# A change to a kernel

A Trainium2 kernel in Tile for eight cores. Each change is traced through the code before it is run; then its result is given, and at the end why.

## The inputs

From the reference program:

~~~python
D_MODEL = 1024
BATCH = 1
SEQ = 256
DEPTH = 2
CHUNK = 64
HEAD_DIM = 64
SWA_HEADS = 8
SWA_KV_HEADS = 2
SWA_WINDOW = 128
WINDOW_CHUNKS = SWA_WINDOW // CHUNK
NUM_BUCKETS = 32
MAX_DISTANCE = 128
GLA_HEADS = 4
GLA_DK = 64
GLA_DV = 128
GLA_GATE_RANK = 16
GLA_GATE_TAU = 16.0
CONV_CH = 512
CONV_K = 3
BRANCH_WIDTH = 512
N_BRANCH = 3
MEM_LEN = 256
X_HEADS = 4
X_HEAD_DIM = D_MODEL // X_HEADS
DENSE_FF = 2816
N_EXPERTS = 8
TOP_K = 2
EXPERT_FF = 3584
MOE_BLOCK = 128
N_DENSE = (DEPTH + 1) // 2
N_MOE = DEPTH // 2
LN_EPS = 1e-5
DEEPNORM_ALPHA = (2 * DEPTH) ** 0.25
DEEPNORM_BETA = (8 * DEPTH) ** -0.25
IN_SPLITS = [SWA_HEADS * HEAD_DIM, SWA_KV_HEADS * HEAD_DIM, SWA_KV_HEADS * HEAD_DIM,
             GLA_HEADS * GLA_DK, GLA_HEADS * GLA_DK, GLA_HEADS * GLA_DV, GLA_HEADS * GLA_DV, GLA_GATE_RANK,
             CONV_CH, CONV_CH, CONV_CH,
             N_BRANCH * D_MODEL]
D_IN = sum(IN_SPLITS)
kernel_name = 'hybrid_gated_swa_gla_conv_moe_deepnorm'
~~~

The reference program's inputs, by name, type and shape, before any split over the cores:

~~~text
x: bfloat16 [1, 256, 1024]
mem: bfloat16 [1, 256, 1024]
w_in: bfloat16 [2, 1024, 6928]
b_merge: bfloat16 [2, 3, 1024]
attn_sink: bfloat16 [2, 8]
rel_bias: bfloat16 [32, 8]
w_alpha2: bfloat16 [2, 16, 256]
b_alpha2: bfloat16 [2, 256]
gla_gain: bfloat16 [2, 512]
conv_w: bfloat16 [2, 3, 512]
w_branch: bfloat16 [2, 3, 512, 1024]
w_out: bfloat16 [2, 1024, 1024]
ln1_g: bfloat16 [2, 1024]
ln1_b: bfloat16 [2, 1024]
w_xq: bfloat16 [2, 1024, 1024]
w_xkv: bfloat16 [2, 1024, 2048]
w_xo: bfloat16 [2, 1024, 1024]
ln2_g: bfloat16 [2, 1024]
ln2_b: bfloat16 [2, 1024]
w_ff_gu: bfloat16 [1, 1024, 5632]
w_ff_d: bfloat16 [1, 2816, 1024]
w_router: bfloat16 [1, 1024, 8]
b_router: bfloat16 [1, 8]
w_e_gu: bfloat16 [1, 8, 1024, 7168]
w_e_d: bfloat16 [1, 8, 3584, 1024]
ln3_g: bfloat16 [2, 1024]
ln3_b: bfloat16 [2, 1024]
~~~

## The kernel

This version passes the check below. Parts that the changes do not touch are left out, as marked.

~~~python
import numpy as np
import ml_dtypes
import concourse.bass as bass
from concourse import mybir
BF = mybir.dt.bfloat16
F32 = mybir.dt.float32
F32R = mybir.dt.float32r
AF = mybir.ActivationFunctionType
OP = mybir.AluOpType
AX = mybir.AxisListType
MESH = ("core_a", "core_b", "hbm")
ALLG = [list(range(8))]
ALPHA = float(4 ** 0.25)
EPS = 1e-5
NB = 88
KO = (0, 2, 4, 6, 1, 3, 5, 7)
PACE = 100
DBG = None
def input_shard_spec():
    return {
        "b_merge": (None, None, MESH),
        "attn_sink": (None, MESH),
        "rel_bias": (None, MESH),
        "w_alpha2": (None, None, ("core_a", "core_b")),
        "b_alpha2": (None, ("core_a", "core_b")),
        "gla_gain": (None, MESH),
        "conv_w": (None, None, MESH),
        "w_branch": (None, None, None, MESH),
        "w_xq": (None, None, ("core_a", "core_b")),
        "w_xo": (None, ("core_a", "core_b"), "hbm"),
        "w_ff_d": (None, MESH, None),
        "w_e_gu": (None, MESH, None, None),
        "w_e_d": (None, MESH, None, None),
    }
def _bucket_onehot():
    rel = np.arange(-127, 64)
    nb, max_exact = 16, 8
    ret = (rel > 0).astype(np.int32) * nb
    n = np.abs(rel)
    large = max_exact + (np.log(np.maximum(n, 1) / max_exact) / np.log(128 / max_exact)
                         * (nb - max_exact)).astype(np.int32)
    large = np.minimum(large, nb - 1)
    b = ret + np.where(n < max_exact, n, large)
    oh = np.zeros((32, 192), np.float32)
    oh[b, np.arange(191)] = 1.0
    return oh
def kernel(tc, ins, outs):
    nc = tc.nc
    V, S, G, T, D = nc.vector, nc.scalar, nc.gpsimd, nc.tensor, nc.sync
    out = outs[0]
    dbg = DBG
    def mm(o, l, r, start, stop, pos=None):
        T.matmul(o, lhsT=l, rhs=r, start=start, stop=stop, tile_position=pos)
    def act(o, i, f, bias=0.0, scale=1.0, acc=None):
        S.activation(o, i, f, bias=bias, scale=scale, accum_out=acc)
    def stt(o, a, s, b, op0, op1, acc=None):
        V.scalar_tensor_tensor(o, a, s, b, op0, op1, accum_out=acc)
# ... lines 58 to 64 left out
    c_iota = np.tile(np.arange(1, 129, dtype=np.float32)[None], (128, 1))
# ... lines 66 to 75 left out
    c_f32 = np.concatenate([c_bones, c_lt, c_rep, c_ident, c_all], 1)
    d_bf = nc.inline_tensor(c_bf, name="cbf")
    d_f32 = nc.inline_tensor(c_f32, name="cf32")
    d_oh = nc.inline_tensor(_bucket_onehot().astype(ml_dtypes.bfloat16), name="coh")
    d_line = nc.dram_tensor("biasline", [64 * 192 + 64], BF)
    pid = D.partition_id()
    with tc.sbuf_pool(name="R1", bufs=1) as R1, \
            tc.sbuf_pool(name="R2", bufs=1) as R2, \
            tc.sbuf_pool(name="R3", bufs=1) as R3, \
            tc.sbuf_pool(name="sb", bufs=1) as sb, \
            tc.psum_pool(name="ps", bufs=8) as pp, \
            tc.manual_schedule(engines={mybir.EngineType.PE, mybir.EngineType.SP}):
        def ps(dtype=F32):
            return pp.tile([128, 512 if dtype == F32 else 1024], dtype, name="bank", tag="bank")
        def st(shape, dtype, name, tag=None, bufs=1):
            return sb.tile(shape, dtype, name=name, tag=tag or name, bufs=bufs)
        cnts = {}
        tbo = {}
        tbn = [5 * 16384]
        def tb(shape, dtype, key, at=None):
            n = int(np.prod(shape[1:])) * (2 if dtype == BF else 4)
            n = (n + 31) // 32 * 32
            if key not in tbo:
                if at is not None:
                    tbo[key] = tbo[at]
                else:
                    tbo[key] = tbn[0]
                    tbn[0] += n
                    assert tbn[0] <= 7 * 16384, (key, tbn[0])
            cnts[key] = cnts.get(key, -1) + 1
            return R1.tile(shape, dtype, name=f"{key}_{cnts[key]}", offset=tbo[key])
        d3o = {}
        d3n = [45056]
        def d3(shape, dtype, key, at=None):
            n = int(np.prod(shape[1:])) * (2 if dtype == BF else 4)
            if key not in d3o and at is not None:
                d3o[key] = d3o[at]
            if key not in d3o:
                d3o[key] = d3n[0]
                d3n[0] += n
                assert d3n[0] <= 56832, (key, d3n[0])
            cnts[key] = cnts.get(key, -1) + 1
            return R2.tile(shape, dtype, name=f"{key}_{cnts[key]}", offset=d3o[key])
        S.preload_act_table_set("natural_log_exp_and_others")
        for key, n in (("rc", 4096), ("rab", 4096), ("wbr", 2048), ("wbc", 2048), ("wfd2", 2048)):
            tbo[key] = tbn[0]
            tbn[0] += n
        cbf = st([128, 1088], BF, "cbf")
        cf = st([128, 520], F32, "cf")
        S.dma_start(out=cbf[:, 0:128], in_=d_bf[:, 0:128])
        ident, Umat, U128, Hm, Om, ones64 = (cbf[:, 0:128], cbf[:, 128:256], cbf[:, 256:384], cbf[:, 384:512],
                                             cbf[:, 512:640], cbf[:, 640:704])
        bones, ltm, rep, identf, allm = (cf[:, 0:128], cf[:, 128:256], cf[:, 256:384],
                                                 cf[:, 384:512], cf[:, 512:520])
        iota1 = cbf[:, 704:704 + NB]
        Esel = [cbf[:, 832:960], cbf[:, 960:1088]]
        xtok = R1.tile([128, 2, 1024], BF, name="xtok", offset=0)
        for tt in range(2):
            S.dma_start(out=xtok[:, tt, :], in_=ins["x"][0, tt * 128:(tt + 1) * 128, :])
        S.dma_start(out=cbf[:, 128:1088], in_=d_bf[:, 128:1088])
        xg = st([128, 256], BF, "xg")
        rb = st([32, 1], BF, "rb")
        oh = st([32, 192], BF, "oh")
        with nc.allow_non_contiguous_dma(reason="tiny parameter vectors"):
            S.dma_start(out=rb[:], in_=ins["rel_bias"][:, :])
        S.dma_start(out=oh[:], in_=d_oh[:, :])
        def ldw(o, i):
            D.dma_start(out=o, in_=i)
            D.nop(cycle_cnt=PACE)
        def load_win(l):
            W = R3.tile([128, 8, 1104], BF, name=f"win{l}", offset=0)
            src = ins["w_in"][l]
            def ld(c0, n, off):
                kk = 8 if n == 16 or (l == 0 and n == 64) else 4 if n == 64 or l == 0 else 2
                for k in range(0, 8, kk):
                    D.dma_start(out=W[:, k:k + kk, c0:c0 + n], in_=src[k * 128:(k + kk) * 128, bass.ds(off, n)].rearrange("(k p) c -> p k c", p=128))
# ... lines 152 to 172 left out
        def load_small(name, shape, src, eng=None):
            t = st(shape, BF, name)
            (eng or G).dma_start(out=t[:], in_=src)
            small[name] = t
            return t
        with nc.allow_non_contiguous_dma(reason="tiny parameter vectors"):
            wa = st([32, 2, 64], BF, "wa")
            G.dma_start(out=wa[0:16, :, :], in_=ins["w_alpha2"][:, :, :].rearrange("l r c -> r l c"))
# ... lines 181 to 183 left out
            sk = load_small("sk", [128, 2], ins["attn_sink"][:, :].rearrange("l o -> (o l)").partition_broadcast(128))
        def load_ln(idx, eng):
            t = st([128, 2, 256], BF, f"lnc{idx}", tag="lnc", bufs=2)
            for j, nm in enumerate(("g", "b")):
                src = ins[f"ln{idx % 3 + 1}_{nm}"][idx // 3].rearrange("(g c) -> g c", g=4)
                eng.dma_start(out=t[:, j, :], in_=src.unsqueeze(1).to_broadcast([4, 32, 256]))
            return t
        wr = st([128, 8, 8], BF, "wr")
        brt = st([32, 8], BF, "brt")
        bm = st([128, 2, 3], BF, "bm")
        with nc.allow_non_contiguous_dma(reason="tiny parameter vectors"):
            D.dma_start(out=bm[:], in_=ins["b_merge"][:, :, :].rearrange("l i p -> p l i"))
            D.dma_start(out=wr[:], in_=ins["w_router"][0].rearrange("(k p) e -> p k e", p=128))
# ... lines 197 to 203 left out
        V.memset(epst[:], EPS)
        onet = st([128, 1], F32, "onet")
        V.memset(onet[:], 1.0)
        xr = st([128, 8, 2, 4, 32], BF, "xr0", tag="xr")
        for tt in range(2):
            tp = ps(BF)
            for kt in range(8):
                T.transpose(tp[:, kt * 128:kt * 128 + 128], xtok[:, tt, kt * 128:kt * 128 + 128], ident)
            for g in range(4):
                for h in range(2):
                    src = tp[:, (2 * g + h) * 128:(2 * g + h) * 128 + 128].rearrange("p (r t) -> p r t", t=32)
                    (V.tensor_copy if (g + h) % 2 else S.copy)(xr[:, tt * 4:tt * 4 + 4, h, g, :], src)
        rbb = st([32, 64], BF, "rbb")
        V.tensor_copy(rbb[:], rb[:].to_broadcast([32, 64]))
        bl = ps()
        mm(bl[0:64, 0:192], rbb[:], oh[:], True, True)
        line = tb([64, 192], BF, "line", at="rab")
        V.tensor_copy(line[:], bl[0:64, 0:192])
        dl = d_line[:]
        S.dma_start(out=dl[0:64 * 192].rearrange("(p c) -> p c", p=64), in_=line[:])
        bias = R2.tile([128, 2, 128], BF, name="bias", offset=56832)
        biasb = tb([64, 128], BF, "biasb", at="wbc")
        skew = dl[63:63 + 64 * 191].rearrange("(p c) -> p c", c=191)[:, 0:128]
        S.dma_start(out=biasb[:], in_=skew)
        for h in range(2):
            for c in range(2):
                V.tensor_copy(bias[64 * h:64 * h + 64, c, :], biasb[:])
        V.memset(bias[0:64, 0, 0:64], -1e30)
        def load_wbr(l):
            t = tb([128, 8, 128], BF, "wbr")
            tcw = tb([64, 8, 128], BF, "wbc")
            for i in range(3):
                dst = t[64 * i:64 * i + 64, :, :] if i < 2 else tcw[:]
                for r in range(0, 8, 4):
                    D.dma_start(out=dst[:, r:r + 4, :],
                                in_=ins["w_branch"][l, i, r * 64:r * 64 + 256].rearrange("(r p) c -> p r c", p=64))
            return t, tcw
        def load_wout(l):
            t = R2.tile([128, 8, 1024], BF, name=f"wout{l}", offset=l * 16384)
            for k in range(8):
                for h in range(2):
                    ldw(t[:, k, h * 512:h * 512 + 512], ins["w_out"][l, k * 128:k * 128 + 128, h * 512:h * 512 + 512])
            return t
        GU6 = 3 * 16384
        GU4 = 4 * 16384
        def fold_load(l):
            wk = R1.tile([128, 8, 256], BF, name=f"wk{l}", offset=GU6)
            wv = R1.tile([128, 8, 256], BF, name=f"wv{l}", offset=GU6 + 4096)
            wq = R1.tile([128, 8, 256], BF, name=f"wq{l}", offset=GU6 + 8192)
            wo = R1.tile([128, 2, 512], BF, name=f"wo{l}", offset=GU6 + 12288)
# ... lines 254 to 256 left out
                            in_=ins["w_xkv"][l, k4 * 256:k4 * 256 + 256, bass.ds(p2 * 256, 256)].rearrange("(k p) c -> p k c", p=128))
            for k4 in range(4):
                D.dma_start(out=wq[:, k4 * 2:k4 * 2 + 2, :],
                            in_=ins["w_xq"][l, k4 * 256:k4 * 256 + 256, :].rearrange("(k p) c -> p k c", p=128))
            for k4 in range(4):
                D.dma_start(out=wv[:, k4 * 2:k4 * 2 + 2, :],
                            in_=ins["w_xkv"][l, k4 * 256:k4 * 256 + 256, bass.ds(p2 * 256 + 1024, 256)].rearrange("(k p) c -> p k c", p=128))
            for k in range(2):
                D.dma_start(out=wo[:, k, :], in_=ins["w_xo"][l, k * 128:k * 128 + 128, :])
            return wk, wv, wq, wo
        memT = R1.tile([128, 8, 256], BF, name="memT", offset=GU4)
        def mem_load():
            t = tb([128, 2, 1024], BF, "memt", at="rc")
            for h in range(2):
                D.dma_start(out=t[:, h, :], in_=ins["mem"][0, h * 128:h * 128 + 128, :])
            return t
        def mem_T(memt):
            for h in range(2):
                tp = ps(BF)
                for kt in range(8):
                    T.transpose(tp[:, kt * 128:kt * 128 + 128], memt[:, h, kt * 128:kt * 128 + 128], ident)
                (V.tensor_copy if h else S.copy)(memT[:, :, h * 128:h * 128 + 128], tp[:].rearrange("p (k m) -> p k m", k=8))
        def fold_tiles(l):
            o0 = GU4 + 4096
            kT = R1.tile([128, 2, 256], BF, name=f"kT{l}", offset=o0)
            vT = R1.tile([128, 2, 256], BF, name=f"vT{l}", offset=o0 + 1024)
            wqT = R1.tile([128, 2, 1024], BF, name=f"wqT{l}", offset=o0 + 2048)
            A = R2.tile([128, 8, 256], BF, name=f"A{l}", offset=32768 + l * 6144)
            B = R2.tile([128, 2, 512], BF, name=f"B{l}", offset=32768 + 4096 + l * 6144)
            return kT, vT, wqT, A, B
        def fold_kv(w, dst):
            b = ps()
            for db in range(2):
                for kt in range(8):
                    mm(b[:, db * 256:db * 256 + 256], w[:, kt, db * 128:db * 128 + 128], memT[:, kt, :], kt == 0, kt == 7)
            S.copy(dst[:].rearrange("p d m -> p (d m)"), b[:])
        def fold_qT(wq, wqT):
            for db in range(2):
                tq = ps(BF)
                for kt in range(8):
                    T.transpose(tq[:, kt * 128:kt * 128 + 128], wq[:, kt, db * 128:db * 128 + 128], ident)
                (V.tensor_copy if db else S.copy)(wqT[:, db, :], tq[:])
        def fold_A(A, wqT, kT):
            for hh in range(4):
                a = ps()
                for k in range(2):
                    kt = hh * 2 + k
                    for db in range(2):
                        mm(a[:, k * 256:k * 256 + 256], wqT[:, db, kt * 128:kt * 128 + 128], kT[:, db, :], db == 0, db == 1)
                (V.tensor_copy if hh % 2 else S.copy)(A[:, hh * 2:hh * 2 + 2, :].rearrange("p k m -> p (k m)"), a[:])
        def fold_B(B, vT, wo):
            for mh in range(2):
                a = ps()
                for db in range(2):
                    mm(a[:], vT[:, db, mh * 128:mh * 128 + 128], wo[:, db, :], db == 0, db == 1)
                (V.tensor_copy if mh else S.copy)(B[:, mh, :], a[:])
        def allgather(dst, src):
            with tc.collective(replica_groups=ALLG, shared_outs=[dst], sems=1) as cc:
                inc = cc.remote_dma_broadcast_einops(dst, src, remote_sem=cc.sems[0], repeat="R p f -> S p R f")
                cc.wait_inc(cc.sems[0], inc, acquire=[dst])
        def alltoall(dst, src, pat):
            with tc.collective(replica_groups=ALLG, shared_outs=[dst], sems=1) as cc:
                inc = cc.remote_dma_broadcast_einops(dst, src, remote_sem=cc.sems[0], rearrange=pat)
                cc.wait_inc(cc.sems[0], inc, acquire=[dst])
        def layer_norm(hps, xres, idx, need_f32=True):
            lnc = lncs[idx]
            r = st([128, 256], F32, "lr")
            stats = st([128, 2], F32, "lstats")
            stt(r[:], xres, ALPHA, hps, OP.mult, OP.add, acc=stats[:, 0:1])
            p = ps()
            act(p[:, 256:512], r[:], AF.Square, acc=stats[:, 1:2])
            mm(p[:, 0:2], bones, stats[:], True, True)
            nv = st([128, 1], F32, "lnv")
            V.tensor_scalar(nv[:], p[:, 0:1], p[:, 0:1], p[:, 1:2], OP.mult, OP.subtract)
            lg = st([128, 1], F32, "llg")
            act(lg[:], nv[:], AF.Ln, bias=epst[:], scale=-1.0)
            rs = st([128, 1], F32, "lrs")
            act(rs[:], lg[:], AF.Exp, scale=-0.5)
            t = st([128, 256], F32, "lt")
            stt(t[:], r[:], p[:, 0:1], lnc[:, 0, :], OP.subtract, OP.mult)
            xb = st([128, 256], BF, "xb")
            stt(xb[:], t[:], rs[:], lnc[:, 1, :], OP.mult, OP.add)
            xf = None
            if need_f32:
                xf = st([128, 256], F32, "xf", bufs=2)
                stt(xf[:], t[:], rs[:], lnc[:, 1, :], OP.mult, OP.add)
            if idx + 2 < 6:
                lncs[idx + 2] = load_ln(idx + 2, D)
            return xb, xf
        def transpose2(xb):
            tp = ps(BF)
            for h in range(2):
                T.transpose(tp[:, h * 128:h * 128 + 128], xb[:, h * 128:h * 128 + 128], ident)
            xT = st([128, 256], BF, "xT")
            S.copy(xT[:, 0:128], tp[:, 0:128])
            V.tensor_copy(xT[:, 128:256], tp[:, 128:256])
            return xT
        def sum8_psum(recv):
            p = ps()
            for r in range(8):
                mm(p[:, 0:256], ident, recv[:, r, :], r == 0, r == 7)
            return p
        def mixer(l, xr, W):
            def xk(kt):
                g, h = kt // 2, kt % 2
                return xr[:, :, h, g, :]
            def chm(c0, n):
                p = ps()
                for kt in KO:
                    mm(p[0:n, 0:256], W[:, kt, c0:c0 + n], xk(kt), kt == 0, kt == 7)
                return p
            p3 = chm(384, 80)
            blr = tb([32, 256], BF, "blr")
            V.memset(blr[:], 1.0)
            V.tensor_copy(blr[0:16, :], p3[64:80, 0:256])
            p0 = chm(0, 128)
            q = tb([64, 256], BF, "q")
            kp = tb([64, 320], BF, "kp")
            V.memset(kp[:, 0:64], 0.0)
            V.tensor_copy(q[:], p0[0:64, 0:256])
            S.copy(kp[:, 64:320], p0[64:128, 0:256])
            pz = ps()
            for tt in range(2):
                mm(pz[:, tt * 64:tt * 64 + 64], blr[0:17, tt * 128:tt * 128 + 128], wa[0:17, l, :], True, True)
            az = tb([128, 128], F32, "az")
            mz = tb([128, 128], F32, "mz")
            V.tensor_scalar(mz[:], pz[:, 0:128], 0.0, 2.0, OP.min, OP.mult)
            V.tensor_tensor(az[:], mz[:], pz[:, 0:128], OP.subtract)
            act(az[:], az[:], AF.Exp)
            act(az[:], az[:], AF.Ln, bias=onet[:])
            la = tb([128, 2, 64], BF, "la")
            stt(la[:].rearrange("p a b -> p (a b)"), mz[:], 0.5, az[:], OP.mult, OP.subtract)
            psc = ps()
            for c in range(4):
                par, tt = c % 2, c // 2
                mm(psc[64 * par:64 * par + 64, tt * 128:tt * 128 + 128], q[:, c * 64:c * 64 + 64],
                   kp[:, c * 64:c * 64 + 128], True, True, pos=(0, 64 * par))
            ptok = [ps(), ps()]
            for tt in range(2):
# ... lines 396 to 403 left out
            pgv = pg[:, 0:512].rearrange("p (a b) -> p a b", b=64)
            mm(pgv[:, 0:5:4, :], Umat, la[:], True, True)
            mm(pgv[:, 1:6:4, :], U128, la[:], True, True)
            for blk, ones in ((2, Hm), (3, Om)):
                mm(pgv[:, blk, :], U128, la[:, 0, :], True, False)
                mm(pgv[:, blk, :], ones, la[:, 1, :], False, True)
            eg = tb([128, 6, 64], F32, "eg")
            act(eg[:].rearrange("p a b -> p (a b)"), pg[:, 0:384], AF.Exp)
# ... lines 412 to 493 left out
            rg = tb([64, 256], F32, "rg")
            act(rg[:], pss[0:64, 0:256], AF.Ln, scale=1.0 / 128.0, bias=epst[0:64, :])
            act(rg[:], rg[:], AF.Exp, scale=-0.5)
            V.tensor_tensor(brs[:], brs[:], pog[0:64, 0:256], OP.mult)
            S.copy(yab[0:64, :], po[0:64, 0:256])
            V.tensor_tensor(yab[64:128, :], brs[:], rg[:], OP.mult)
            with tc.collective(replica_groups=ALLG, shared_outs=[rc[:], rab[:]], sems=2) as cc:
                i1 = cc.remote_dma_broadcast_einops(rc[:], yc[:], remote_sem=cc.sems[0], repeat="R p f -> S p R f")
                i2 = cc.remote_dma_broadcast_einops(rab[:], yab[:], remote_sem=cc.sems[1], repeat="R p f -> S p R f")
                cc.wait_inc(cc.sems[0], i1, acquire=[rc[:]])
                cc.wait_inc(cc.sems[1], i2, acquire=[rab[:]])
            pgt1 = chm(720, 128)
            pgt2 = chm(720 + 128, 128)
            for i, pgt in ((2, pgt0), (0, pgt1), (1, pgt2)):
                act(eg3[:, i, :], pgt[:, 0:256], AF.Exp, bias=nbm[:, l, i:i + 1], scale=-1.0)
                act(eg3[:, i, :], eg3[:, i, :], AF.Ln, bias=onet[:])
                act(eg3[:, i, :], eg3[:, i, :], AF.Exp, scale=-1.0)
            return rc, rab, eg3
        def merge(l, rc, rab, eg3, wbr, wbc, wout, fill=None):
            pc = ps()
            for r in range(8):
                mm(pc[:, 0:256], wbc[:, r, :], rc[:, r, :], r == 0, r == 7, pos=(0, 0))
            m = d3([128, 256], F32, "m")
            V.tensor_tensor(m[:], pc[:, 0:256], eg3[:, 2, :], OP.mult)
            pa, pb = ps(), ps()
            for r in range(8):
                mm(pa[:, 0:256], wbr[0:64, r, :], rab[0:64, r, :], r == 0, r == 7, pos=(0, 0))
                mm(pb[:, 0:256], wbr[64:128, r, :], rab[64:128, r, :], r == 0, r == 7, pos=(64, 0))
            ma = d3([128, 256], F32, "ma")
            mb = d3([128, 256], F32, "mb")
            V.tensor_tensor(ma[:], pa[:, 0:256], eg3[:, 0, :], OP.mult)
            V.tensor_tensor(mb[:], pb[:, 0:256], eg3[:, 1, :], OP.mult)
            V.tensor_tensor(m[:], m[:], ma[:], OP.add)
            mT = d3([128, 256], BF, "mT")
            V.tensor_tensor(mT[:], m[:], mb[:], OP.add)
            rm = st([128, 8, 32], BF, f"rm{l}", tag="rm")
            alltoall(rm[:], mT[:], "R p (S t) -> S p R t")
            if fill:
                fill()
            ph = ps()
            for k in range(8):
                for g in range(4):
                    mm(ph[32 * g:32 * g + 32, 0:256], rm[:, k, :], wout[:, k, g * 256:g * 256 + 256], k == 0, k == 7, pos=(0, 32 * g))
            return ph
        def gather_xT(xb, nm):
            xr = st([128, 8, 2, 4, 32], BF, nm, tag="xr")
            xT = st([128, 256], BF, "xT")
            tp = ps(BF)
            with tc.collective(replica_groups=ALLG, shared_outs=[xr[:]], sems=2) as cc:
                incs = []
                for h in range(2):
                    T.transpose(tp[:, h * 128:h * 128 + 128], xb[:, h * 128:h * 128 + 128], ident)
                    (V.tensor_copy if h else S.copy)(xT[:, h * 128:h * 128 + 128], tp[:, h * 128:h * 128 + 128])
                    incs.append(cc.remote_dma_broadcast_einops(xr[:, :, h, :, :].rearrange("p r g t -> p r (g t)"), xT[:, h * 128:h * 128 + 128],
                                                               remote_sem=cc.sems[h], repeat="R p f -> S p R f"))
                for h in range(2):
                    cc.wait_inc(cc.sems[h], incs[h], acquire=[xr[:, :, h, :, :]])
            return xr
        def cross(l, xr, A, B, fill=None):
            psc = [ps(), ps()]
            for tt in range(2):
                for kt in KO:
                    for r in range(4):
                        mm(psc[tt][32 * r:32 * r + 32, 0:256], xr[:, tt * 4 + r, kt % 2, kt // 2, :], A[:, kt, :],
                           kt == 0, kt == 7, pos=(0, 32 * r))
            nm = st([128, 2], F32, "xnm")
            dn = st([128, 2], F32, "xdn")
            p = d3([128, 2, 256], F32, "xp", at="sbf")
            pb = d3([128, 2, 256], BF, "xpb", at="gv")
            pT = d3([128, 2, 256], BF, "xpT", at="kh")
            for tt in range(2):
                V.reduce_max(nm[:, tt:tt + 1], psc[tt][:, 0:256], axis=AX.X)
                V.tensor_scalar(nm[:, tt:tt + 1], nm[:, tt:tt + 1], -1.0 / 16.0, None, OP.mult)
                act(p[:, tt, :], psc[tt][:, 0:256], AF.Exp, bias=nm[:, tt:tt + 1], scale=1.0 / 16.0, acc=dn[:, tt:tt + 1])
                V.reciprocal(dn[:, tt:tt + 1], dn[:, tt:tt + 1])
                V.tensor_scalar(pb[:, tt, :], p[:, tt, :], dn[:, tt:tt + 1], None, OP.mult)
                tp = ps(BF)
                for mh in range(2):
                    T.transpose(tp[:, mh * 128:mh * 128 + 128], pb[:, tt, mh * 128:mh * 128 + 128], ident)
                (V.tensor_copy if tt else S.copy)(pT[:, :, tt * 128:tt * 128 + 128], tp[:, 0:256].rearrange("p (a b) -> p a b", a=2))
            pS = R3.tile([128, 8, 256], BF, name="pSx1", offset=0) if l else tb([128, 8, 256], BF, f"pSx{l}", at="rc")
            for s2 in range(4):
                py = ps()
                for s1 in range(2):
                    sl = s2 * 2 + s1
                    for mh in range(2):
                        for g in range(2):
                            o = 64 * mh + 32 * g
                            mm(py[o:o + 32, s1 * 256:s1 * 256 + 256], pT[:, mh, sl * 32:sl * 32 + 32],
                               B[:, mh, g * 256:g * 256 + 256], True, True, pos=(0, o))
                (V.tensor_copy if s2 % 2 else S.copy)(pS[:, 2 * s2:2 * s2 + 2, :].rearrange("p a b -> p (a b)"), py[:])
            pR = R3.tile([128, 8, 256], BF, name="pRx1", offset=4096) if l else tb([128, 8, 256], BF, f"pRx{l}", at="rab")
            alltoall(pR[:], pS[:], "R p S f -> S p R f")
            if fill:
                fill()
            ph = ps()
            for r in range(8):
                mm(ph[:, 0:256], Esel[r % 2], pR[:, r, :], r == 0, r == 7)
            return ph
        memt = mem_load()
        wbr0 = load_wbr(0)
# ... lines 595 to 599 left out
        wfg = R1.tile([128, 8, 704], BF, name="wfg", offset=2 * 16384)
        wfd01 = R1.tile([128, 2, 1024], BF, name="wfd01", offset=2 * 16384 + 11264)
# ... lines 602 to 611 left out
        def load_gu(j):
            t = R1.tile([128, 8, 2, 512], BF, name=f"gu{j}", offset=j * 16384)
            for k in range(8):
                for u in range(2):
                    ldw(t[:, k, u, :], ins["w_e_gu"][0, 0, k * 128:k * 128 + 128, u * 3584 + j * 512:u * 3584 + j * 512 + 512])
            gu[j] = t
# ... lines 618 to 620 left out
        kT1, vT1, wqT1, A1, B1 = fold_tiles(1)
        fw1 = fold_load(1)
        ph = merge(0, *mx0, *wbr0, wout0, fill=lambda: fold_kv(fw0[0], kT0))
# ... lines 624 to 626 left out
        wbr1 = load_wbr(1)
        wout1 = load_wout(1)
        x1b, x1f = layer_norm(ph[:, 0:256], xg[:], 0)
# ... lines 630 to 634 left out
        def fill0():
            fold_kv(fw1[0], kT1)
        ph = cross(0, xr, A0, B0, fill0)
        fold_qT(fw1[2], wqT1)
        x2b, x2f = layer_norm(ph[:, 0:256], x1f[:], 1)
        xr1 = gather_xT(x2b, "xr1")
        fold_A(A1, wqT1, kT1)
        hT = tb([128, 3, 256], BF, "hT", at="eg")
        for j in range(3):
            n = 128 if j < 2 else 96
            pgu = [ps(), ps()]
            for u in range(2):
                for kt in KO:
                    g, h = kt // 2, kt % 2
                    mm(pgu[u][0:n, 0:256], wfg[:, kt, u * 352 + j * 128:u * 352 + j * 128 + n], xr1[:, :, h, g, :], kt == 0, kt == 7)
            e = tb([128, 256], F32, f"ffe{j % 2}", at=("brs", "rg")[j % 2])
            act(e[0:n, :], pgu[0][0:n, 0:256], AF.Exp, scale=-1.0)
            act(e[0:n, :], e[0:n, :], AF.Ln, bias=onet[0:n, :])
            act(e[0:n, :], e[0:n, :], AF.Exp, scale=-1.0)
            V.tensor_tensor(e[0:n, :], pgu[0][0:n, 0:256], e[0:n, :], OP.mult)
            V.tensor_tensor(hT[0:n, j, :], e[0:n, :], pgu[1][0:n, 0:256], OP.mult)
        load_gu(2)
        pS = tb([128, 8, 256], BF, "pS0", at="rc")
        pds = [ps() for _ in range(4)]
        def ffd(o, sl, js):
            for j in js:
                n = 128 if j < 2 else 96
                for g in range(4):
                    mm(o[32 * g:32 * g + 32, :], hT[0:n, j, sl * 32:sl * 32 + 32],
                       wfdk[j][0:n, g * 256:g * 256 + 256], j == 0, j == 2, pos=(0, 32 * g))
# ... lines 665 to 667 left out
            ffd(pds[sl][:, 0:256], sl, (2,))
            (V.tensor_copy if sl % 2 else S.copy)(pS[:, sl, :], pds[sl][:, 0:256])
        for s2 in range(2, 4):
            p = ps()
            for s1 in range(2):
                ffd(p[:, s1 * 256:s1 * 256 + 256], s2 * 2 + s1, (0, 1, 2))
            (V.tensor_copy if s2 % 2 else S.copy)(pS[:, 2 * s2:2 * s2 + 2, :].rearrange("p a b -> p (a b)"), p[:])
        pR = tb([128, 8, 256], BF, "pR0", at="rab")
        alltoall(pR[:], pS[:], "R p S f -> S p R f")
        fold_kv(fw1[1], vT1)
        ph = sum8_psum(pR)
        fold_B(B1, vT1, fw1[3])
        x3b, x3f = layer_norm(ph[:, 0:256], x2f[:], 2)
        xr2 = gather_xT(x3b, "xr2")
        load_gu(3)
        load_gu(4)
        mx1 = mixer(1, xr2, W1)
        ph = merge(1, *mx1, *wbr1, wout1)
        x1b, x1f = layer_norm(ph[:, 0:256], x3f[:], 3)
        load_gu(5)
        load_gu(6)
        wdk = [None] * 28
        def load_wd(nm, k0, k1, off):
            t = R2.tile([128, k1 - k0, 1024], BF, name=nm, offset=off)
            for k in range(k0, k1):
                wdk[k] = t[:, k - k0, :]
                for h in range(2):
                    D.dma_start(out=wdk[k][:, h * 512:h * 512 + 512], in_=ins["w_e_d"][0, 0, k * 128:k * 128 + 128, h * 512:h * 512 + 512])
        load_wd("wda", 0, 16, 0)
        ph = cross(1, gather_xT(x1b, "xrc1"), A1, B1)
        x2b, x2f = layer_norm(ph[:, 0:256], x1f[:], 4)
        load_wd("wdb", 16, 28, 32768)
        xm = st([128, 8, 256], BF, "xm", tag="xr")
        xTf = st([128, 256], F32, "xTf", tag="lr")
        tpf = ps()
        for h in range(2):
            T.transpose(tpf[:, h * 128:h * 128 + 128], x2f[:, h * 128:h * 128 + 128], identf)
        V.tensor_copy(xTf[:], tpf[:, 0:256])
        pl = ps()
        for kt in range(8):
            g, h = kt // 2, kt % 2
            mm(pl[0:32, 0:8], xTf[:, h * 128 + g * 32:h * 128 + g * 32 + 32], wrf[:, kt, :], kt == 0, kt == 7)
        lg = st([32, 8], F32, "rlg")
        V.tensor_tensor(lg[:], pl[0:32, 0:8], brt[:], OP.add)
        m8 = st([32, 8], F32, "rm8")
        V.max(m8[:], lg[:])
        nm1 = st([32, 1], F32, "rnm1")
        V.tensor_scalar(nm1[:], m8[:, 0:1], -1.0, None, OP.mult)
        e8 = st([32, 8], F32, "re8")
        act(e8[:], lg[:], AF.Exp, bias=nm1[:])
        nume = st([32, 8], F32, "rnum")
        dn8 = st([32, 1], F32, "rdn")
        stt(nume[:], lg[:], m8[:, 1:2], e8[:], OP.is_ge, OP.mult, acc=dn8[:])
        V.reciprocal(dn8[:], dn8[:])
        comb = st([32, 8], F32, "comb")
        V.tensor_scalar(comb[:], nume[:], dn8[:], None, OP.mult)
        cwr = st([32, 8], F32, "cwr")
        with tc.collective(replica_groups=ALLG, shared_outs=[xm[:], cwr[:]], sems=2) as cc:
            i1 = cc.remote_dma_broadcast_einops(xm[:], x2b[:], remote_sem=cc.sems[0], repeat="R p f -> S p R f")
            i2 = cc.remote_dma_broadcast_einops(cwr[:], comb[:], remote_sem=cc.sems[1], rearrange="R p S -> S p R")
            cc.wait_inc(cc.sems[1], i2, acquire=[cwr[:]])
            cc.wait_inc(cc.sems[0], i1, acquire=[xm[:]])
        prp = ps()
        mm(prp[:, 0:8], rep[0:32, :], cwr[:], True, True)
        cwm = st([128, 8], F32, "cwm")
        V.tensor_copy(cwm[:], prp[:, 0:8])
        mask = st([128, 8], F32, "mask")
        rtot = st([128, 1], F32, "rtot")
        V.tensor_scalar(mask[:], cwm[:], 0.0, 0.0, OP.is_gt, OP.add, accum_out=rtot[:])
        pb_ = ps()
        mm(pb_[:, 0:1], ltm, rtot[:], True, True)
        base = st([128, 1], F32, "base")
        V.tensor_copy(base[:], pb_[:, 0:1])
        inc = st([128, 8], F32, "incl")
        zer = st([128, 8], F32, "zer")
        V.memset(zer[:], 0.0)
        V.tensor_tensor_scan(inc[:], mask[:], zer[:], base[:], OP.add, OP.add)
        posm = st([128, 8], BF, "posm")
        V.tensor_tensor(posm[:], inc[:], mask[:], OP.mult)
        pcn = ps()
        mm(pcn[0:8, 0:1], allm, rtot[:], True, True)
        cnti = st([8, 1], mybir.dt.int32, "cnti")
        V.tensor_copy(cnti[:], pcn[0:8, 0:1])
        pS = R3.tile([128, 8, 256], BF, name="pS1", offset=12544)
        def expert_block(b, first):
            oh8 = R3.tile([128, 8, NB], BF, name=f"oh{b}", offset=0)
            pm = posm
            if b:
                pm = st([128, 8], BF, f"posm{b}")
                V.tensor_scalar(pm[:], posm[:], -float(b * NB), None, OP.add)
            V.tensor_tensor(oh8[:], iota1.unsqueeze(1).to_broadcast([128, 8, NB]),
                            pm[:].unsqueeze(2).to_broadcast([128, 8, NB]), OP.is_equal)
            ohw = R3.tile([32, 8, NB], BF, name=f"ohw{b}", offset=2816)
            V.tensor_tensor(ohw[:], oh8[0:32, :, :], cwm[0:32, :].unsqueeze(2).to_broadcast([32, 8, NB]), OP.mult)
            xgT = R3.tile([128, 8, NB], BF, name=f"xgT{b}", offset=1408)
            pgs = [ps() for _ in range(4)]
            for h in range(2):
                for r in range(8):
                    for g in range(4):
                        mm(pgs[g][:, h * NB:h * NB + NB], xm[32 * g:32 * g + 32, r, h * 128:h * 128 + 128],
                           oh8[32 * g:32 * g + 32, r, :], r == 0, r == 7, pos=(32 * g, 0))
            for g in range(4):
                (V.tensor_copy if g % 2 else S.copy)(xgT[:, 2 * g:2 * g + 2, :].rearrange("p a b -> p (a b)"), pgs[g][:, 0:2 * NB])
            ohT = R3.tile([128, 8, 32], BF, name=f"ohT{b}", offset=4224)
            tpo = ps(BF)
            for r in range(8):
                T.transpose(tpo[0:NB, r * 32:r * 32 + 32], ohw[:, r, :], ident[0:32, 0:32])
            V.tensor_copy(ohT[0:NB, :, :].rearrange("p a b -> p (a b)"), tpo[0:NB, 0:256])
            hm = R3.tile([128, 28, NB], BF, name=f"hm{b}", offset=4736)
            for j in range(7):
                pgu = [ps(), ps()]
                for jj in range(4):
                    for u in range(2):
                        for kt in range(8):
                            mm(pgu[u][:, jj * NB:jj * NB + NB], gu[j][:, kt, u, jj * 128:jj * 128 + 128], xgT[:, kt, :], kt == 0, kt == 7)
                e = R3.tile([128, 4 * NB], F32, name=f"moe_e{b}_{j}", offset=9664 + (j % 2) * 1408)
                act(e[:], pgu[0][:, 0:4 * NB], AF.Exp, scale=-1.0)
                act(e[:], e[:], AF.Ln, bias=onet[:])
                act(e[:], e[:], AF.Exp, scale=-1.0)
                V.tensor_tensor(e[:], pgu[0][:, 0:4 * NB], e[:], OP.mult)
                V.tensor_tensor(hm[:, j * 4:j * 4 + 4, :].rearrange("p a b -> p (a b)"), e[:], pgu[1][:, 0:4 * NB], OP.mult)
            ysb = R3.tile([128, 1024], BF, name=f"ysb{b}", offset=0)
            py = [ps(), ps()]
            for k in range(28):
                for h in range(2):
                    mm(py[h][0:NB, :], hm[:, k, :], wdk[k][:, h * 512:h * 512 + 512], k == 0, k == 27)
            S.copy(ysb[0:NB, 0:512], py[0][0:NB, :])
            V.tensor_copy(ysb[0:NB, 512:1024], py[1][0:NB, :])
            for s2 in range(4):
                p = ps()
                for s1 in range(2):
                    for g in range(4):
                        mm(p[32 * g:32 * g + 32, s1 * 256:s1 * 256 + 256], ohT[0:NB, s2 * 2 + s1, :],
                           ysb[0:NB, g * 256:g * 256 + 256], True, True, pos=(0, 32 * g))
                dst = pS[:, 2 * s2:2 * s2 + 2, :].rearrange("p a b -> p (a b)")
                if first:
                    (V.tensor_copy if s2 % 2 else S.copy)(dst, p[:])
                else:
                    V.tensor_tensor(dst, dst, p[:], OP.add)
        pR = st([128, 8, 256], BF, "pR1")
        with tc.collective(replica_groups=ALLG, shared_outs=[pR[:]], sems=1) as cc:
            expert_block(0, True)
            cnt = nc.values_load(cnti[0:1, 0:1], min_val=0, max_val=256)
            with tc.If(cnt > NB):
                expert_block(1, False)
                with tc.If(cnt > 2 * NB):
                    expert_block(2, False)
            inc = cc.remote_dma_broadcast_einops(pR[:], pS[:], remote_sem=cc.sems[0], rearrange="R p S f -> S p R f")
            cc.wait_inc(cc.sems[0], inc, acquire=[pR[:]])
        ph = sum8_psum(pR)
        x3b, _ = layer_norm(ph[:, 0:256], x2f[:], 5, need_f32=False)
        xo = st([128, 8, 256], BF, "xo", tag="xr")
        allgather(xo[:], x3b[:])
        for g in range(4):
            (D if g % 2 else S).dma_start(out=out[0, :, g * 256:g * 256 + 256].rearrange("(r t) c -> t r c", t=32),
                                          in_=xo[32 * g:32 * g + 32, :, :])
        print("TB", tbn[0] - 5 * 16384, "D3", d3n[0] - 49152)
        if dbg is not None:
            dbg(locals())
~~~

## The check

Each version is built for the chip and then run in the instruction-level simulator with its race detector on. The run must end, and the outputs must be finite and agree with the reference within bounds. A version can fail by a data race, a semaphore race, a deadlock, NaN or inf, wrong values, a read of memory that it has not written, or a refusal by the build. The simulator fills memory that was never written with NaN and refuses most reads of bytes that still belong to an earlier tile. Tile gives a tile its slot at its first write; tiles of one tag take their slots in the order in which the code first writes them, while other ready work may be reordered; a deadlock over slots is found when the kernel is built. The race detector takes semaphore waits and drains, with what follows from them, as order. Queue order serves between TensorE's matmuls and transposes, except in the row-tile case below; on another engine it does not order a compute instruction's write after an earlier compute instruction's read, whatever the distance. It also counts as data races, when nothing orders them, two engines on one PSUM bank and 32-partition quadrant, reads included; two matmuls from different row tiles of one tiling mode into one bank and quadrant; and two Pool instructions in which different Q7 cores both read or both write the same 16 partitions, the cores being counted from each operand's start partition. A wait on an engine's compute instruction covers its earlier compute instructions. Most reads of SBUF or PSUM bytes last written under another tensor's name are refused, padding included.

## Change 1, to the kernel above

~~~diff
--- before.py
+++ after.py
@@ -14,7 +14,7 @@
 EPS = 1e-5
 NB = 88
 KO = (0, 2, 4, 6, 1, 3, 5, 7)
-PACE = 100
+PACE = 150
 DBG = None
 def input_shard_spec():
     return {
@@ -89,6 +89,10 @@
             return pp.tile([128, 512 if dtype == F32 else 1024], dtype, name="bank", tag="bank")
         def st(shape, dtype, name, tag=None, bufs=1):
             return sb.tile(shape, dtype, name=name, tag=tag or name, bufs=bufs)
+        def warm(n):
+            p = ps()
+            for _ in range(n):
+                mm(p[:, 0:512], ident, cbf[:, 0:512], True, True)
         cnts = {}
         tbo = {}
         tbn = [5 * 16384]
@@ -213,22 +217,7 @@
                 for h in range(2):
                     src = tp[:, (2 * g + h) * 128:(2 * g + h) * 128 + 128].rearrange("p (r t) -> p r t", t=32)
                     (V.tensor_copy if (g + h) % 2 else S.copy)(xr[:, tt * 4:tt * 4 + 4, h, g, :], src)
-        rbb = st([32, 64], BF, "rbb")
-        V.tensor_copy(rbb[:], rb[:].to_broadcast([32, 64]))
-        bl = ps()
-        mm(bl[0:64, 0:192], rbb[:], oh[:], True, True)
-        line = tb([64, 192], BF, "line", at="rab")
-        V.tensor_copy(line[:], bl[0:64, 0:192])
-        dl = d_line[:]
-        S.dma_start(out=dl[0:64 * 192].rearrange("(p c) -> p c", p=64), in_=line[:])
-        bias = R2.tile([128, 2, 128], BF, name="bias", offset=56832)
-        biasb = tb([64, 128], BF, "biasb", at="wbc")
-        skew = dl[63:63 + 64 * 191].rearrange("(p c) -> p c", c=191)[:, 0:128]
-        S.dma_start(out=biasb[:], in_=skew)
-        for h in range(2):
-            for c in range(2):
-                V.tensor_copy(bias[64 * h:64 * h + 64, c, :], biasb[:])
-        V.memset(bias[0:64, 0, 0:64], -1e30)
+        warm(4)
         def load_wbr(l):
             t = tb([128, 8, 128], BF, "wbr")
             tcw = tb([64, 8, 128], BF, "wbc")
@@ -266,7 +255,7 @@
             return wk, wv, wq, wo
         memT = R1.tile([128, 8, 256], BF, name="memT", offset=GU4)
         def mem_load():
-            t = tb([128, 2, 1024], BF, "memt", at="rc")
+            t = R2.tile([128, 2, 1024], BF, name="memt", offset=16384)
             for h in range(2):
                 D.dma_start(out=t[:, h, :], in_=ins["mem"][0, h * 128:h * 128 + 128, :])
             return t
@@ -318,14 +307,18 @@
             with tc.collective(replica_groups=ALLG, shared_outs=[dst], sems=1) as cc:
                 inc = cc.remote_dma_broadcast_einops(dst, src, remote_sem=cc.sems[0], rearrange=pat)
                 cc.wait_inc(cc.sems[0], inc, acquire=[dst])
-        def layer_norm(hps, xres, idx, need_f32=True):
+        def layer_norm(hps, xres, idx, need_f32=True, w0=0, w1=0):
             lnc = lncs[idx]
             r = st([128, 256], F32, "lr")
             stats = st([128, 2], F32, "lstats")
             stt(r[:], xres, ALPHA, hps, OP.mult, OP.add, acc=stats[:, 0:1])
             p = ps()
             act(p[:, 256:512], r[:], AF.Square, acc=stats[:, 1:2])
+            if w0:
+                warm(w0)
             mm(p[:, 0:2], bones, stats[:], True, True)
+            if w1:
+                warm(w1)
             nv = st([128, 1], F32, "lnv")
             V.tensor_scalar(nv[:], p[:, 0:1], p[:, 0:1], p[:, 1:2], OP.mult, OP.subtract)
             lg = st([128, 1], F32, "llg")
@@ -356,6 +349,23 @@
             for r in range(8):
                 mm(p[:, 0:256], ident, recv[:, r, :], r == 0, r == 7)
             return p
+        bias = R2.tile([128, 2, 128], BF, name="bias", offset=56832)
+        def make_bias():
+            rbb = st([32, 64], BF, "rbb")
+            V.tensor_copy(rbb[:], rb[:].to_broadcast([32, 64]))
+            bl = ps()
+            mm(bl[0:64, 0:192], rbb[:], oh[:], True, True)
+            line = tb([64, 192], BF, "line", at="rab")
+            V.tensor_copy(line[:], bl[0:64, 0:192])
+            dl = d_line[:]
+            S.dma_start(out=dl[0:64 * 192].rearrange("(p c) -> p c", p=64), in_=line[:])
+            biasb = tb([64, 128], BF, "biasb", at="wbc")
+            skew = dl[63:63 + 64 * 191].rearrange("(p c) -> p c", c=191)[:, 0:128]
+            S.dma_start(out=biasb[:], in_=skew)
+            for h in range(2):
+                for c in range(2):
+                    V.tensor_copy(bias[64 * h:64 * h + 64, c, :], biasb[:])
+            V.memset(bias[0:64, 0, 0:64], -1e30)
         def mixer(l, xr, W):
             def xk(kt):
                 g, h = kt // 2, kt % 2
@@ -370,6 +380,8 @@
             V.memset(blr[:], 1.0)
             V.tensor_copy(blr[0:16, :], p3[64:80, 0:256])
             p0 = chm(0, 128)
+            if l == 0:
+                make_bias()
             q = tb([64, 256], BF, "q")
             kp = tb([64, 320], BF, "kp")
             V.memset(kp[:, 0:64], 0.0)
@@ -535,7 +547,7 @@
                 for g in range(4):
                     mm(ph[32 * g:32 * g + 32, 0:256], rm[:, k, :], wout[:, k, g * 256:g * 256 + 256], k == 0, k == 7, pos=(0, 32 * g))
             return ph
-        def gather_xT(xb, nm):
+        def gather_xT(xb, nm, w=0):
             xr = st([128, 8, 2, 4, 32], BF, nm, tag="xr")
             xT = st([128, 256], BF, "xT")
             tp = ps(BF)
@@ -546,6 +558,8 @@
                     (V.tensor_copy if h else S.copy)(xT[:, h * 128:h * 128 + 128], tp[:, h * 128:h * 128 + 128])
                     incs.append(cc.remote_dma_broadcast_einops(xr[:, :, h, :, :].rearrange("p r g t -> p r (g t)"), xT[:, h * 128:h * 128 + 128],
                                                                remote_sem=cc.sems[h], repeat="R p f -> S p R f"))
+                if w:
+                    warm(w)
                 for h in range(2):
                     cc.wait_inc(cc.sems[h], incs[h], acquire=[xr[:, :, h, :, :]])
             return xr
@@ -677,13 +691,13 @@
         fold_kv(fw1[1], vT1)
         ph = sum8_psum(pR)
         fold_B(B1, vT1, fw1[3])
-        x3b, x3f = layer_norm(ph[:, 0:256], x2f[:], 2)
-        xr2 = gather_xT(x3b, "xr2")
+        x3b, x3f = layer_norm(ph[:, 0:256], x2f[:], 2, w1=5)
+        xr2 = gather_xT(x3b, "xr2", 5)
         load_gu(3)
         load_gu(4)
         mx1 = mixer(1, xr2, W1)
-        ph = merge(1, *mx1, *wbr1, wout1)
-        x1b, x1f = layer_norm(ph[:, 0:256], x3f[:], 3)
+        ph = merge(1, *mx1, *wbr1, wout1, fill=lambda: warm(7))
+        x1b, x1f = layer_norm(ph[:, 0:256], x3f[:], 3, w0=3, w1=5)
         load_gu(5)
         load_gu(6)
         wdk = [None] * 28
@@ -694,8 +708,8 @@
                 for h in range(2):
                     D.dma_start(out=wdk[k][:, h * 512:h * 512 + 512], in_=ins["w_e_d"][0, 0, k * 128:k * 128 + 128, h * 512:h * 512 + 512])
         load_wd("wda", 0, 16, 0)
-        ph = cross(1, gather_xT(x1b, "xrc1"), A1, B1)
-        x2b, x2f = layer_norm(ph[:, 0:256], x1f[:], 4)
+        ph = cross(1, gather_xT(x1b, "xrc1", 5), A1, B1, lambda: warm(9))
+        x2b, x2f = layer_norm(ph[:, 0:256], x1f[:], 4, w0=3, w1=5)
         load_wd("wdb", 16, 28, 32768)
         xm = st([128, 8, 256], BF, "xm", tag="xr")
         xTf = st([128, 256], F32, "xTf", tag="lr")
@@ -727,6 +741,7 @@
             i2 = cc.remote_dma_broadcast_einops(cwr[:], comb[:], remote_sem=cc.sems[1], rearrange="R p S -> S p R")
             cc.wait_inc(cc.sems[1], i2, acquire=[cwr[:]])
             cc.wait_inc(cc.sems[0], i1, acquire=[xm[:]])
+        warm(8)
         prp = ps()
         mm(prp[:, 0:8], rep[0:32, :], cwr[:], True, True)
         cwm = st([128, 8], F32, "cwm")
@@ -752,9 +767,6 @@
         def expert_block(b, first):
             oh8 = R3.tile([128, 8, NB], BF, name=f"oh{b}", offset=0)
             pm = posm
-            if b:
-                pm = st([128, 8], BF, f"posm{b}")
-                V.tensor_scalar(pm[:], posm[:], -float(b * NB), None, OP.add)
             V.tensor_tensor(oh8[:], iota1.unsqueeze(1).to_broadcast([128, 8, NB]),
                             pm[:].unsqueeze(2).to_broadcast([128, 8, NB]), OP.is_equal)
             ohw = R3.tile([32, 8, NB], BF, name=f"ohw{b}", offset=2816)
@@ -809,9 +821,9 @@
             expert_block(0, True)
             cnt = nc.values_load(cnti[0:1, 0:1], min_val=0, max_val=256)
             with tc.If(cnt > NB):
-                expert_block(1, False)
-                with tc.If(cnt > 2 * NB):
-                    expert_block(2, False)
+                with tc.For_i(0, 2, 1):
+                    V.tensor_scalar(posm[:], posm[:], -float(NB), None, OP.add)
+                    expert_block(1, False)
             inc = cc.remote_dma_broadcast_einops(pR[:], pS[:], remote_sem=cc.sems[0], rearrange="R p S f -> S p R f")
             cc.wait_inc(cc.sems[0], inc, acquire=[pR[:]])
         ph = sum8_psum(pR)
~~~

### Trace

1. Hunks, in order:
- `PACE` 100 to 150: the SP nop inside `ldw`.
- `warm(n)`: one `bank` PSUM tile, n matmuls of `ident` with `cbf[:, 0:512]`.
- The bias block leaves the top level and `warm(4)` takes its place. It held `rbb`, `bl`, `line` (at "rab"), `biasb` (at "wbc") and `bias` (R2, 56832).
- `memt` moves from R1 at "rc" to R2 at 16384.
- `layer_norm` gains `w0` and `w1`.
- `bias` is declared before `mixer`; `make_bias()` holds the old block and is called in `mixer` for l == 0 after `p0`.
- `gather_xT` gains `w`, a warm inside the collective.
- Calls pass the warm counts, and `warm(8)` precedes `prp`.
- The `posm{b}` copy goes; blocks 1 and 2 become `tc.For_i(0, 2, 1)` with in-place `posm`.

2. `PACE`: only `D.nop(cycle_cnt=PACE)` uses it. It changes time, with no bytes or waits involved.

3. `warm`: the output is `p[:, 0:512]` in F32, 512 × 4 = 2048 bytes, exactly one bank. The stationary operand is `ident` [128,128] bf16 and the moving operand [128,512] bf16 in SBUF, both legal for TensorE. Who writes `cbf[:, 0:512]`? Columns 0:128 come from the first S DMA and 128:1088 from the second, both earlier in the code and under the name `cbf`. Repeated writes into one bank from one engine with the same full-array tile are in queue order. Each has start True, so nothing accumulates. The tile has no reader, so its release depends on the last matmul alone.

4. Can `warm` starve the eight banks? In `layer_norm`, `p` is first written by `act(p[:, 256:512], r[:], AF.Square, ...)`, and `warm(w0)` takes the next bank. PE then waits for Square to take its slot. Square needs `r`, which needs `hps`, already produced by earlier PE work. In `merge`'s fill, `pc`, `pa` and `pb` have readers before the collective. In `cross`, the two `psc`, two `tp` and four `py` all have readers that do not depend on later PE work. No cycle over banks arises here.

5. `warm(w)` inside `gather_xT`'s collective comes after both transposes and before the waits. It touches neither `xr` nor `xT` and needs no increment from another core. `warm(8)` before `prp` is likewise independent of `cwr`.

6. `memt` in R2: [128,2,1024] bf16 takes 4096 bytes, 16384 to 20480. `wout0` ends at 16384. `wout1` starts there, but `load_wout(1)` is written after `merge(0, ...)`. `A0` starts at 32768. The readers of `memt` are in `mem_T`, whose call is among the left-out lines, and `kT0` used in the fill of merge 0 needs `memT` by then. No overlap with an earlier live tile appears.

7. `make_bias`, first half. `rb` and `oh` are loaded by S DMAs near the start. `bl` is written by PE after the eight matmuls of `p0`. `line` [64,192] bf16 is 384 bytes at the "rab" offset. The `rab` tile of layer 0 is filled by the collective at the end of the mixer, after `bias` has been consumed. So `line` can come and go before `rab` needs its bytes. The DRAM write from `line` and the `skew` read are the same pair of S DMAs as before; Tile orders them by dependency.

8. `make_bias`, second half: `biasb = tb([64, 128], BF, "biasb", at="wbc")`. `tb` sets `tbo["biasb"] = tbo["wbc"]`, so `biasb` covers the first 256 bytes of the 2048-byte "wbc" slot on partitions 0 to 63. Who else has those bytes then? `load_wbr` does `tcw = tb([64, 8, 128], BF, "wbc")`, 8 × 128 × 2 = 2048 bytes at the same offset and on the same 64 partitions. The overlap is certain.

9. Order of those two tiles before the change: the bias block stood ahead of even the definition of `load_wbr`. So `biasb` was written, copied four times into `bias` and finished; then `wbr0 = load_wbr(0)` took the bytes.

10. Order after the change: the top-level code runs `memt = mem_load()`, then `wbr0 = load_wbr(0)`, then left-out lines. `mx0`, used at `merge(0, *mx0, *wbr0, wout0, ...)`, is not assigned in any printed line, so the mixer 0 call lies in a left-out part. Can that part precede `load_wbr(0)`? The lines between the `cross` definition and `memt = mem_load()` are all printed, and every earlier gap precedes the `mixer` definition or lies within it. So the call comes after `wbr0 = load_wbr(0)`, and `biasb` is written in code after `wbc_0`.

11. When is `wbc_0` released? Its reader is `mm(pc[:, 0:256], wbc[:, r, :], rc[:, r, :], ...)` in merge 0, r = 0 to 7. That needs `rc`, which comes from the mixer's collective, issued after the mixer's work.

12. What does `biasb` wait for? If `wbc_0` has its bytes, `S.dma_start(out=biasb[:], in_=skew)` cannot take a slot until merge 0 has read `wbc_0`. Chain: `biasb` → four `V.tensor_copy(bias[...], biasb[:])` → `bias` → layer-0 attention. The lines reading `bias` are left out, but `bias` is built only in the l == 0 path and declared just before `mixer`, so its user is in the mixer. `S.copy(yab[0:64, :], po[0:64, 0:256])` then carries the attention result to the collective. PE is in manual order, so merge 0's matmuls also stand behind the mixer's attention matmuls. Merge 0 waits for the mixer, the mixer for `bias`, `bias` for `biasb`, and `biasb` for merge 0. That is a cycle over a slot.

13. Could the scheduler give `biasb` the bytes first, leaving `wbc_0` to wait on SP without a cycle? A slot goes to the first write. `wbc_0`'s writes are SP DMAs in manual order with free bytes and no data dependency; printed SP work ahead of them is loads that have no data or slot to wait for. `biasb`'s first write needs W columns 384:464 and 0:128 loaded, sixteen matmuls, `bl`, the copy to `line`, a DRAM store completing, then the `skew` read. The Trainium skill gives a DMA about 2 µs of fixed cost, and at least two such completions stand in that chain. `wbc_0` comes first on any likely schedule.

14. Remaining place, the loop. `posm` holds values 0 to 256, exact in bf16. Trip 0 subtracts 88, trip 1 reaches -176; unselected zeros become -88 and -176, matching none of 1..88. With 88 < cnt ≤ 176, trip 1's one-hot is all zero, giving `xgT` = 0, `hm` = 0, and an addition of zero to `pS`. Values hold.

15. Weighing: the warms, `memt` and the loop show no fault. The "wbc" overlap makes a slot cycle that scheduling is unlikely to avoid, and it is met when the kernel is built, ahead of any run. The forecast is a deadlock at `biasb` against `wbc_0`. The doubt left is a scheduler that serves `biasb` before the SP load.

Verdict before the run: it deadlocks (chance of passing: 9 in 100).

### Result

The version deadlocked.

~~~text
concourse.bass_interp.DeadlockException: Deadlock detected!
Tile biasb_0_333 (needed by I-334, InstDMACopy from kernel.py::364) is waiting for a slot of tag 'offset=92160 bytes=256 bufs=1 align_bytes=32' of pool 'R1' (bufs=1); live tiles on the bytes of that tag's free slots: wbc_0_218.
Tile wk1_614 (needed by I-618, InstDMACopy from kernel.py::245) is waiting for a slot of tag 'offset=49152 bytes=4096 bufs=1 align_bytes=32' of pool 'R1' (bufs=1); all of that tag's slots are held by wk0_225.
If the tiles on a line above must be live at the same time, raise bufs= for their tag or give some of them another tag.
If tiles on the same bytes must be live at the same time, give one of them other bytes, for example with offset= or a larger ring window.
Core 0, ins I-335, InstTensorCopy from kernel.py::367 deadlocked waiting for instruction I-334, InstDMACopy from kernel.py::364 to complete in instruction I-335
Core 0, ins I-336, InstTensorCopy from kernel.py::367 deadlocked waiting for instruction I-334, InstDMACopy from kernel.py::364 to complete in instruction I-336
Core 0, ins I-339, InstMemset from kernel.py::368 deadlocked waiting for instruction I-335, InstTensorCopy from kernel.py::367 to complete in instruction I-339
Core 0, ins I-453, InstTensorScalarPtr from kernel.py::57 deadlocked waiting for instruction I-337, InstTensorCopy from kernel.py::367 to complete in instruction I-453
Core 0, ins I-453, InstTensorScalarPtr from kernel.py::57 deadlocked waiting for instruction I-338, InstTensorCopy from kernel.py::367 to complete in instruction I-453
Core 0, ins I-453, InstTensorScalarPtr from kernel.py::57 deadlocked waiting for instruction I-339, InstMemset from kernel.py::368 to complete in instruction I-453
Core 0, ins I-453, InstTensorScalarPtr from kernel.py::57 deadlocked waiting f
~~~

## Trying a fix

Steps 8 to 12 found it: `biasb_0_333`, needed by DMA I-334, waits at offset 92160, which is 81920 + 4096 + 4096 + 2048, held by `wbc_0_218`. A repair that leaves `make_bias` in the mixer needs bytes free mid-mixer; "rab" already serves `line`, whose store precedes the `skew` read.

~~~diff
--- before.py
+++ after.py
@@ -360,5 +360,5 @@
             dl = d_line[:]
             S.dma_start(out=dl[0:64 * 192].rearrange("(p c) -> p c", p=64), in_=line[:])
-            biasb = tb([64, 128], BF, "biasb", at="wbc")
+            biasb = tb([64, 128], BF, "biasb", at="rab")
             skew = dl[63:63 + 64 * 191].rearrange("(p c) -> p c", c=191)[:, 0:128]
             S.dma_start(out=biasb[:], in_=skew)
~~~

At "rab" `biasb` waits only for `line`, whose last use is the DRAM store that the `skew` read needs anyway. The layer-0 `rab` is likely first written by the collective at the mixer's end, after `bias` is built. The slot holds 4096 bytes and `biasb` takes 256, so no total grows. `wk1_614` waited for `wk0_225` downstream of merge 0. What remains is a fault that the deadlock hid, chiefly in the `For_i` inside the `If` and the collective. Chance of passing: 80 in 100.

The patched version passed the check.

The run confirms that "rab" can carry `biasb` and that the loop behind the deadlock passes; no chip ran the patched version. The patch cures the fault for the check. It adds a wait of `biasb` for the release of `line`, which the `skew` read waits for anyway, and gives up no part of the change. When `rab` is first written was guessed from left-out lines. Bytes of its own for `biasb` would also do, if the limit in `tb` allows.

## Why change 1 failed

Of tiles placed by offset that overlap, Tile keeps the first writes in program order, each waiting for the last use of the tiles written earlier on its bytes. So the last use of the earlier tile must not depend on the later one. Before change 1 the bias block stood ahead of `load_wbr(0)`, and `biasb` was used up before the branch weights took the bytes.

On a chip. The build stops while the instructions are being ordered, so no program exists and nothing reaches a chip.

The trace in hindsight. The forecast was right. Steps 8 to 12 decided it. Step 12 inferred the user of `bias` from left-out lines; the wait of I-453 for the copies and the memset fits it. Step 13 took the order of the two tiles for a matter of likely timing, and step 15 left a doubt over it; Tile keeps first writes on shared bytes in program order, so there was none. Step 6 left the call of `mem_T` open, being unprinted; the patched version keeps `memt` at its new place in R2 and passes. The loop of step 14 passed with it. The trace did not foresee the wait of `wk1`, which went away with the cycle.

To carry over. When code that first writes a tile on shared bytes (`offset=`, or `at=` here) is moved, check which of the overlapping tiles is now written first, and whether the last use of that tile depends on a tile written later on its bytes.
